# A change to a kernel

A Trainium2 kernel in raw Bass. Each change is traced through the code before it is run; then its result is given, and at the end why.

## The inputs

From the reference program:

~~~python
D_MODEL = 1024
BATCH = 1
SEQ = 256
DEPTH = 1
CHUNK = 64
Q_BLOCK = 128
HEAD_DIM = 64
D_MIX = D_MODEL
SB_HEADS = 8
SB_WIDTH = SB_HEADS * HEAD_DIM
RW_WIDTH = D_MIX - SB_WIDTH
RW_HEADS = RW_WIDTH // HEAD_DIM
DECAY_LORA = 64
AAA_LORA = 64
GATE_LORA = 128
RW_PROJ = 3 * RW_WIDTH + DECAY_LORA + AAA_LORA + GATE_LORA
PROJ_WIDTH = 3 * SB_WIDTH + RW_PROJ
D_FF = 2816
FFN_HALF = 0.5
RMS_EPS = 1e-6
LNX_EPS = 64e-5
GRID_W = 64
CTX_LEN = 256
EPS = 1e-6
N_HEADS = 8
HEAD_DIM_2 = D_MODEL // 16
QK_W = N_HEADS * 2 * HEAD_DIM_2
V_W = N_HEADS * 2 * HEAD_DIM_2
ATTN_SCALE = HEAD_DIM_2 ** -0.5
ROT_FREQS = HEAD_DIM_2 // 4
ROPE_BASE = 10000.0
LAMBDA_STD = 0.1
F_GROUPS = 4
F_GROUP_DIM = D_MODEL // 8
F_W = F_GROUPS * F_GROUP_DIM
Q_OFF = 0
K_OFF = Q_OFF + QK_W
V_OFF = K_OFF + QK_W
F_OFF = V_OFF + V_W
GA_OFF = F_OFF + F_W
GF_OFF = GA_OFF + D_MODEL
PROJ_W = GF_OFF + D_MODEL
N_GROUPS = 4
EXPERTS_PER_GROUP = 4
N_EXPERTS = N_GROUPS * EXPERTS_PER_GROUP
def setup_inputs(seed=0):
    out = dict(first_inputs(seed))
    for name, value in second_inputs(seed + 1).items():
        if name != "x":
            out[name + "_2"] = value
    return out
def setup_inputs(seed=0):
    import zlib
    import numpy as np
    out = dict(_drawn_inputs(seed))
    spreads = {}
    factors = {'sb_q_norm': 3.624,
     'sb_k_norm': 3.914,
     'rw_w2': 5.597,
     'rw_a0': 3.681,
     'rw_k_k': 4.615,
     'rw_k_a': 3.308,
     'rw_ln_w': 3.91,
     'rw_ln_b': 8.0,
     'norm_ffn2': 3.319,
     'b_mod_2': 3.524,
     'norm1_g_2': 8.0,
     'norm2_g_2': 6.545,
     'lam_q1_2': 64.0,
     'lam_k1_2': 64.0,
     'lam_q2_2': 5.192,
     'lam_k2_2': 4.702,
     'subln_g_2': 8.0,
     'b_router_group_2': 8.0,
     'b_router_expert_2': 8.0,
     'final_g_2': 8.106}
    for name, (base, spread) in spreads.items():
        noise = np.random.default_rng([zlib.crc32(name.encode()), seed]).standard_normal(out[name].shape)
        drawn = base * np.exp(spread * noise) if base else spread * noise
        out[name] = __import__('jax').numpy.asarray(drawn.astype(out[name].dtype))
    for name, factor in factors.items():
        out[name] = (out[name] * factor).astype(out[name].dtype)
    return out
~~~

## The kernel

This version passes the check below. Parts that the changes do not touch are left out, as marked.

~~~python
from contextlib import ExitStack
import numpy as np
import concourse.bass as bass
from concourse import mybir
P = 128
F32 = mybir.dt.float32
F32R = mybir.dt.float32r
U32 = mybir.dt.uint32
ACT = mybir.ActivationFunctionType
ALU = mybir.AluOpType
AX_X = mybir.AxisListType.X
T = 256
TT = T // P
D = 1024
KT = D // P
# ... lines 16 to 18 left out
CH = 64
NCH = T // CH
# ... lines 21 to 39 left out
def constant_table():
# ... lines 41 to 50 left out
    strict = (i[:, None] < i[None, :]) * 1.0
# ... lines 52 to 60 left out
    inv = (1.0 / (np.float32(10000.0) ** (np.arange(16, dtype=np.float32) / np.float32(16)))).astype(np.float32)
# ... lines 62 to 69 left out
    kn = 2 * np.pi * (np.outer(tok, tok) % T) / T
    dn = np.stack([np.cos(kn), -np.sin(kn)], 1).reshape(TT, P, 2, T)
    put("dft_n", dn.transpose(1, 0, 2, 3))
    half = (i[:, None] // CH == np.arange(2)[None, :]) * 1.0
# ... lines 74 to 115 left out
            "w_router_group_2", "w_router_expert_2", "w_exp_gate_2", "w_exp_up_2", "w_exp_down_2"]
def build(nc, a, out):
    ctx = ExitStack()
    with ctx:
# ... lines 120 to 131 stand in the diff
            "pe_rms": [("sbo_ms", 2), ("y_mean", 2), ("y_var", 2)],
# ... lines 133 to 142 stand in the diff
                         ("logits_kept_v", 1), ("picked_0", 1), ("rounds", 1),
                         ("gain_kept", 2), ("n6_gained", 3), ("n6_inv", 2)],
            "dve_out": [("sb_out", 4), ("y_centred", 2), ("rw_out", 1)],
            "dve_tail": [("lam_prod", 1), ("head_gain", 1), ("y_four", 2), ("y_mix", 4),
# ... lines 147 to 149 left out
        for what, count, tags in (("ss", 2, ("n1", "n2", "n3", "ctx", "n4", "n5", "n6")),
# ... lines 151 to 168 left out
        def S(name):
            group = base.get(name, (name, 0))[0]
            if group not in sems:
                sems[group] = ctx.enter_context(nc.semaphore(group))
            return sems[group]
        def W(name, n):
            before = base.get(name, (name, 0))[1]
            return S(name), n + before if before else n
# ... lines 177 to 188 left out
        arena, arena_r = with_r("arena", [P, 27 * 1024])
        modc = sb("modc", [P, 48])
        small = sb("small", [P, 72])
        c_pad = sb("c_pad", [P, KT, 32])
        ps = ctx.enter_context(nc.psum_tensor("ps", [P, 8, 512], F32))
        def C(name):
            at, n = CONSTS[name]
            return cst[:, at:at + n]
# ... lines 197 to 199 left out
        def A(blk, n=1024, off=0):
            return arena[:, blk * 1024 + off:blk * 1024 + off + n]
# ... lines 202 to 208 left out
        def cols(n):
# ... lines 210 to 293 left out
        mod_rows = hall[:, 0].rearrange("p k n -> p (k n)")
# ... lines 295 to 309 left out
        arz = A(16, 4096).rearrange("p (q k c j n) -> p q k c j n", q=2, k=4, c=NCH, j=2)
        b_bar, k_bar, bonus = tiles(20), tiles(21), tiles(22)
        vz = A(0, 2048).rearrange("p (q t n) -> p q t n", q=2, t=TT)
        b_tok = A(13).rearrange("p (t n) -> p t n", t=TT)
        k_tok = A(10).rearrange("p (t n) -> p t n", t=TT)
        ab_t, rb_t, ak_t, rk_t = (A(j).rearrange("p (i n) -> p i n", n=CH) for j in (6, 7, 8, 9))
        q_raw, kn = tiles(23), tiles(24)
        v_sb = A(25).rearrange("p (t n) -> p t n", t=TT)
        q_sb = tiles(4)
        sb_a = A(2, 2048).rearrange("p (g h q n) -> p g h q n", g=2, h=2, q=2)
        sb_b = A(5).rearrange("p (h k n) -> p h k n", h=2, k=4)
        z_a = ps[:, 2:6, :].rearrange("p (g h) (q n) -> p g h q n", g=2, q=2)
        z_b = ps[:, 0:2, :].rearrange("p h (k n) -> p h k n", k=4)
        mix = [tiles(26), tiles(2)]
        inv_t, inv_tt, inv_x = (A(j).rearrange("p (i n) -> p i n", n=CH) for j in (23, 11, 15))
        def blocks_of(ap, level, odd):
# ... lines 326 to 332 stand in the diff
        y_rw, y_c, y_n = tiles(15), tiles(24), tiles(4)
        w_end = small[:, 0:16].rearrange("p (k c) -> p k c", k=4)
        halves_ss, half_mean = small[:, 0:4], small[:, 4:6]
        ssum, rstd = small[:, 16:18], small[:, 18:20]
# ... lines 337 to 389 left out
        EPS_COL, LNX_COL = C("eps")[:, 0:1], C("eps")[:, 1:2]
        def banks(b0):
            return ps[:, b0:b0 + 2, :].rearrange("p b (f n) -> p (b f) n", f=2)
# ... lines 393 to 403 left out
        def _(sp):
# ... lines 405 to 440 left out
            for i in range(24):
                vec_, part = divmod(i, 4)
# ... lines 443 to 459 left out
            def load_expert(m, four, u=0):
                w, c = (w_gu[m // 4], m % 4 // 2) if m < 8 else (w_dn, m % 4 // 2)
                src = w.rearrange("(q i) c p k n -> q i c p k n", i=4)[bass.ds(four, 1), 2 * u + m % 2, c, :, :, :].squeeze(0)
# ... lines 463 to 536 left out
        def _(pool):
            pool.memset(first_eps, EPS).then_inc(S("c_zero"), 1)
            pool.memset(c_pad[:, :, :], 0.0).then_inc(S("c_zero"), 1)
            pool.wait_ge(*W("c_zero", 2))
            pool.wait_ge(*W("zeros_read", 1))
            pool.wait_ge(*W("c_silu", 1))
            c0 = VEC_AT["c_2"][0]
            for r in range(2):
                pool.tensor_copy(c_pad[:, :, r], vec[:, c0 + 8 * r:c0 + 8 * r + 8]).then_inc(S("c_padded"), 1)
            pool.wait_ge(*W("w_used", N_FFN1 + 3 * FFC))
# ... lines 547 to 567 stand in the diff
            for j in range(4):
                gates = mod_rows.rearrange("p (v n) -> p v n", n=256)[32 * j:32 * j + 1, 2:6:3, :]
                pool.tensor_tensor(gates, gates, gate_bias[32 * j:32 * j + 1, :, :], ALU.add).then_inc(
                    S("gates_biased"), 1)
            pool.wait_ge(*W("heads_sq", 16))
            pool.memset(c_pad[:, :, :], 0.0).then_inc(S("w_zero"), 1)
        @block.tensor
        def _(pe):
# ... lines 576 to 579 left out
            def mm(out_, lhsT, rhs, start=True, stop=True, group=False):
                return pe.matmul(out_, lhsT, rhs, start=start, stop=stop, skip_group_check=group)
# ... lines 582 to 600 left out
            def outward(tag, bank, w_hi_, w_lo_, by, low_half=None):
                for k0 in range(0, KT, by):
                    ks = range(k0, k0 + by)
                    f_of = lambda w, k, f: w[:, k, f * P:(f + 1) * P]
                    out_ = lambda f: ps[:, bank, f * T:(f + 1) * T]
# ... lines 606 to 627 left out
            def ffn(n0, tag):
                def half(n, bank, it, first=False):
# ... lines 630 to 633 left out
                    if n == N_FFN1 + 1:
                        pe.wait_ge(*W("w_hi", 2))
                        for f in range(2):
                            out_ = ps[:, bank, f * T:(f + 1) * T]
# ... lines 638 to 702 left out
                    m.then_inc(S("w_used"), 1)
            def mod_part(i):
                vec_, part = divmod(i, 4)
# ... lines 706 to 719 stand in the diff
            def mod_turned():
                pe.wait_ge(*W("mod_kept", 3))
                pe.wait_ge(*W("y_centred", 2))
                for q, vec_ in enumerate(MOD_VECTORS[:2]):
                    for h in range(2):
                        pe.transpose(ps[:, 0, q * 256 + h * P:q * 256 + (h + 1) * P],
                                     mod_rows[:, 256 * vec_ + h * P:256 * vec_ + (h + 1) * P], ident)
# ... lines 727 to 733 left out
            pe.wait_ge(*W("c_zero", 2))
# ... lines 735 to 767 left out
            def four(b0, f, sem):
                for k in range(4):
                    m = f(ps[:, b0 + k // 2, (k % 2) * T:(k % 2 + 1) * T], k)
                    if k % 2:
                        m.then_inc(S(sem), 1)
# ... lines 773 to 796 left out
            def by_token(src, b0, sem):
                for t in range(TT):
                    for k in range(4):
                        m = pe.transpose(ps[:, b0 + t, k * P:(k + 1) * P], src[:, k, t * P:(t + 1) * P], ident)
                    m.then_inc(S(sem), 1)
            pe.wait_ge(*W("bonus_v", 1))
# ... lines 803 to 812 left out
            pe.wait_ge(*W("v_tok", 4))
# ... lines 814 to 816 left out
            pe.wait_ge(*W("k_root", 1))
            pe.wait_ge(*W("k_bar", 1))
            by_token(k_bar, 6, "k_turned")
            def gram(src, t, b0, sem):
                for h in range(8):
                    for c in range(2):
                        m = mm(ps[c * CH:(c + 1) * CH, b0 + h // 4, (h % 4) * P:(h % 4 + 1) * P],
                               src[:, h // 2, (2 * t + c) * CH:(2 * t + c + 1) * CH],
                               arz[:, h % 2, h // 2, 2 * t + c, :, :])
                    if h % 4 == 3:
                        m.then_inc(S(sem), 1)
            pe.wait_ge(*W("arz", 4))
# ... lines 829 to 844 stand in the diff
                for h in range(2):
                    rows_ = slice(h * HD, (h + 1) * HD)
# ... lines 847 to 858 stand in the diff
                        mm(z_a[:, g, h, q, P:T], C("neg_ones"), sp_, start=False, group=True)
                        m = mm(z_b[:, h, 2 * g + q, :], C("neg_tri"), sp_, start=False, group=True)
                m.then_inc(S("sb_sum"), 1)
            def sb_values(g):
                for q in range(2):
                    p = 2 * g + q
                    pe.wait_ge(*W("sb_att", 2 * g + 2))
                    for h in range(2):
                        o = ps[h * HD:(h + 1) * HD, 2 + g, q * T:(q + 1) * T]
                        v_ = v_sb[:, :, (2 * p + h) * HD:(2 * p + h + 1) * HD]
# ... lines 869 to 929 stand in the diff
                    o = ps[rows_, 0, h * CH:(h + 1) * CH]
                    if c:
                        mm(o, arz[:, h % 2, h // 2, c, 0, :], state[:, c % 2, h // 2, :], stop=False)
                    m = mm(o, ak_t[:, 8 * t + h, :], vz[:, c % 2, t, h * HD:(h + 1) * HD], start=c == 0)
                m.then_inc(S("rec_rhs"), 1)
                for i in (10 + 4 * c, 11 + 4 * c) if c < 3 else (22,):
                    mod_part(i)
                pe.wait_ge(*W("rhs_kept", c + 1))
                for h in range(8):
                    m = mm(ps[rows_, 1, h * CH:(h + 1) * CH], inv_tt[:, 8 * t + h, :],
                           rhs_z[:, c % 2, h * HD:(h + 1) * HD])
                m.then_inc(S("rec_u"), 1)
                for i in (12 + 4 * c, 13 + 4 * c) if c < 3 else (23,):
                    mod_part(i)
# ... lines 944 to 949 stand in the diff
                        mm(o, b_tok[:, t, h * HD:(h + 1) * HD], u_z[:, c % 2, h * HD:(h + 1) * HD], stop=False)
                        m = mm(o, k_tok[:, t, h * HD:(h + 1) * HD], vz[:, c % 2, t, h * HD:(h + 1) * HD],
                               start=False)
# ... lines 953 to 964 left out
            pe.wait_ge(*W("mod_kept", 3))
# ... lines 966 to 979 left out
            def product(j, group):
# ... lines 981 to 985 left out
                b0 = 6 if j == 3 else 2 * (j % 2)
# ... lines 987 to 1004 left out
            def keys(j, c, sem):
# ... lines 1006 to 1012 left out
                m.then_inc(S(sem), 1)
# ... lines 1014 to 1285 left out
        def _(act):
            def f(out_, in_, func, **kw):
                return act.activation(out_, in_, func, **kw)
            def fetch(func):
                f(small[:, 70:71], EPS_COL, func)
            def norm(tag):
                for t in range(TT):
                    first = tag == "n1"
                    act.wait_ge(*(W(f"x_in{t}", 16) if first else W(norm_after[tag], 2 + t)))
                    if t and not first:
                        half, rest = x[:, t, 0:512], x[:, t, 512:1024]
# ... lines 1297 to 1304 left out
                        f(rstd[:, t:t + 1], halves_ss[:, 1:2], ACT.Sqrt, scale=1.0 / D,
                          bias=half_mean[:, 0:1]).then_inc(S(tag + "_root"), 1)
                    else:
# ... lines 1308 to 1310 left out
                        f(rstd[:, t:t + 1], ssum[:, t:t + 1], ACT.Sqrt, scale=1.0 / D,
                          bias=first_eps if first else EPS_COL).then_inc(S(tag + "_root"), 1)
# ... lines 1313 to 1321 left out
            def split(n, it=None, per=0):
# ... lines 1323 to 1333 left out
                f(hi(n), slot(n), ACT.Copy).then_inc(S("w_hi"), 1)
            act.dma_start(cst[:, 0:early], a["consts"][:, 0:early]).then_inc(S("ident_in"), 16)
            act.dma_start(vec[:, :], a["vectors"]).then_inc(S("vec_in"), 16)
            act.wait_ge(*W("c_zero", 1))
            f(small[:, 70:71], first_eps, ACT.Sqrt)
            norm("n1")
            for g in range(2):
                act.wait_ge(*(W(f"w_in_slot{N_FFN1 % RING}", 16) if g else W("first_in", 16)))
                f(hi_cols(N_FFN1)[:, 4 * g:4 * g + 4, :], cols(N_FFN1)[:, 4 * g:4 * g + 4, :], ACT.Copy).then_inc(
# ... lines 1343 to 1367 left out
            def high_in(j):
                n = N_WIN + j
                act.wait_ge(*W(f"w_in_slot{n % RING}", 16 * (n // RING + 1)))
                f(win_hi(j), cols(n), ACT.Copy).then_inc(S("win_hi"), 1)
# ... lines 1372 to 1382 left out
            def copy_out(j):
                act.wait_ge(*W("w_used", N_WIN + j + 1))
                bank = ps[:, j % 4, :].rearrange("p (f n) -> p f n", f=2)
# ... lines 1386 to 1393 left out
                if j < 11:
                    o = (q_raw if j < 9 else kn)[:, 2 * ((j - 7) % 2):2 * ((j - 7) % 2) + 2, :]
                else:
                    o = v_sb[:, :, (j - 11) * 256:(j - 10) * 256]
                f(o, bank, ACT.Copy).then_inc(S("win_copied"), 1)
# ... lines 1399 to 1404 stand in the diff
            for k in range(4):
                act.wait_ge(*W("lora_w", k // 2 + 1))
                f(sig_w[:, k, :], ps[:, 4 + k // 2, (k % 2) * T:(k % 2 + 1) * T], ACT.Sigmoid,
                  bias=V("rw_w0", k)).then_inc(S("sig_w"), 1)
            for k in range(4):
                act.wait_ge(*W("lora_a", k // 2 + 1))
                f(av[:, k, :], ps[:, 6 + k // 2, (k % 2) * T:(k % 2 + 1) * T], ACT.Sigmoid,
                  bias=V("rw_a0", k)).then_inc(S("sig_a"), 1)
# ... lines 1413 to 1419 left out
            f(w_end, w_in_.rearrange("p k (c n) -> p k c n", n=CH)[:, :, :, CH - 1], ACT.Copy).then_inc(
# ... lines 1421 to 1425 left out
            for h in range(2):
                act.wait_ge(*W("lora_g", h + 1))
                f(g_rw[:, 2 * h:2 * h + 2, :], ps[:, 4 + h, :].rearrange("p (f n) -> p f n", f=2),
                  ACT.Copy).then_inc(S("g_copied"), 1)
# ... lines 1430 to 1433 left out
            f(sq, banks(6), ACT.Sqrt, scale=float(HD)).then_inc(S("kk_norm"), 1)
# ... lines 1435 to 1449 left out
            f(sb_sq_q, banks(4), ACT.Sqrt, bias=EPS_COL).then_inc(S("q_root"), 1)
            copy_out(10)
            act.wait_ge(*W("win_copied", 11))
            f(sb_sq_k, kn, ACT.Square).then_inc(S("k_sq"), 1)
            for t in range(TT):
                act.wait_ge(*W("b_turned", t + 1))
                f(b_tok[:, t, :], ps[:, 4 + t, :], ACT.Copy).then_inc(S("b_tok"), 1)
            copy_out(11)
            act.wait_ge(*W("k_ms", 2))
            f(sb_sq_k, banks(6), ACT.Sqrt, bias=EPS_COL).then_inc(S("k_root"), 1)
            copy_out(12)
            act.wait_ge(*W("arz", 4))
# ... lines 1462 to 1516 stand in the diff
                act.wait_ge(*W("u_zero", 1))
                f(rhs_z[rows_, c % 2, :], ps[rows_, 0, :], ACT.Copy).then_inc(S("rhs_kept"), 1)
                act.wait_ge(*W("rec_y", c + 1))
                f(y_rw[:, :, c * CH:(c + 1) * CH], ps[:, 2 + c % 2, 0:256].rearrange("p (k n) -> p k n", k=4),
                  ACT.Copy).then_inc(S("y_kept"), 1)
                if c == 1:
                    keep_mod(1)
# ... lines 1524 to 1528 left out
            f(y_n, banks(2), ACT.Sqrt, bias=LNX_COL).then_inc(S("y_root"), 1)
# ... lines 1530 to 1533 left out
            act.wait_ge(*W("gates_biased", 4))
# ... lines 1535 to 1541 left out
            for t in range(TT):
# ... lines 1543 to 1545 left out
                f(small[:, 24 + t:25 + t], small[:, 22 + t:23 + t], ACT.Sqrt, scale=1.0 / D,
                  bias=EPS_COL).then_inc(S("ctx_root"), 1)
            def mod(j, k):
                return modc[:, 8 * j + k:8 * j + k + 1]
            def ctx_columns():
                act.wait_ge(*W("mod_cols", 3))
                act.wait_ge(*W("ctx_turned", 4))
                for k in range(4, 8):
                    f(ctx_h[:, k, :], ps[:, 4 + k // 2, (k % 2) * T:(k % 2 + 1) * T], ACT.Identity,
                      scale=mod(5, k), bias=mod(4, k)).then_inc(S("ctx_cols_a"), 1)
                act.wait_ge(*W("ctx_cols_v", 4))
                act.wait_ge(*W("ctx_cols_a", 4))
                f(both_hi[:, 0], ctx_h, ACT.Copy).then_inc(S("ctx_high"), 1)
            def ctx_keys(j):
                act.wait_ge(*W("ctx_part", j + 1))
                f(k_all[:, 2 * j:2 * j + 2, 0:T], ps[:, j, :].rearrange("p (f n) -> p f n", f=2), ACT.Copy).then_inc(
# ... lines 1562 to 1571 left out
            f(both_hi[:, 1], hall[:, 1], ACT.Copy).then_inc(S("n4_high"), 1)
# ... lines 1573 to 1575 left out
            def keep_product(j):
                act.wait_ge(*W("w_used", N_WIN2 + j + 1))
                b0 = 2 * (j % 2) if j < 14 else 0
                if j == 3:
                    b0 = 6
                    f(k_all[:, 2 * j:2 * j + 2, 0:T], ps[:, b0:b0 + 2, 0:T], ACT.Copy)
                if j < 8:
                    if j >= 2:
                        act.wait_ge(*W("roped", j - 1))
                    f(rope_raw[j % 2], halves(3 + j) if j < 3 else ps[:, 6:8, T:2 * T] if j == 3 else halves(b0),
                      ACT.Copy).then_inc(S("w2_copied"), 1)
# ... lines 1587 to 1595 left out
            def attend(h):
                for t in range(TT):
# ... lines 1598 to 1601 left out
                    for i in range(2):
                        f(probs[n % 4][:, i, :], ps[:, 4 + 2 * t + i, :], ACT.Exp, scale=HD ** -0.5,
                          bias=small[:, 28 + 2 * t + i:29 + 2 * t + i],
# ... lines 1605 to 1758 left out
        def _(v):
            steps = [0]
            def link(ins):
                steps[0] += 1
                ins.then_inc(S("v_step"), 1)
                v.wait_ge(*W("v_step", steps[0]))
            stt, ts, tt = v.scalar_tensor_tensor, v.tensor_scalar, v.tensor_tensor
# ... lines 1766 to 1780 left out
            def norm_cols(tag, gain, shift=None, b0=0, c=1):
                for k in range(4):
                    v.wait_ge(*W(tag + "_turned", k // 2 + 1))
                    src = ps[:, b0 + k // 2, (k % 2) * T:(k % 2 + 1) * T]
# ... lines 1785 to 1827 left out
            for g in range(2):
                part = slice(4 * g, 4 * g + 4)
# ... lines 1830 to 1889 left out
            v.wait_ge(*W("reset_mask", 1))
# ... lines 1891 to 1916 left out
            stt(kk, kk, 1.0, sq, ALU.mult, ALU.mult).then_inc(S("kk_unit"), 1)
# ... lines 1918 to 1928 left out
            for j, src, scale, w in ((0, kk, "neg_half", w_ex), (1, xr, "half", w_in_)):
                for q in range(2):
                    stt(arz[:, q, :, :, j, :].rearrange("p k c n -> p (k c) n"), chunks(src),
                        C(scale)[:, q:q + 1], chunks(w), ALU.mult, ALU.mult).then_inc(S("arz"), 1)
# ... lines 1933 to 1935 left out
            stt(bonus, banks(4), float(HD), xv, ALU.mult, ALU.mult).then_inc(S("bonus_v"), 1)
# ... lines 1937 to 1940 left out
            stt(q_sb, q_raw, small[:, 20:21], sb_sq_q, ALU.mult, ALU.mult).then_inc(S("q_ready"), 1)
            v.wait_ge(*W("arz", 4))
            for t in range(TT):
                v.wait_ge(*W("v_turned", t + 1))
                for q in range(2):
                    ts(vz[:, q, t, :], ps[:, 6 + t, :], C("half")[:, q:q + 1], None, ALU.mult).then_inc(
# ... lines 1947 to 1961 stand in the diff
                v.wait_ge(*W("sb_ln", j + 1))
                link(stt(o, z, 0.0, o, ALU.max, ALU.add))
                tt(masked, masked, C("causal")[:, 0:P].unsqueeze(1).broadcast_to([P, masked.shape[1], P]),
                   ALU.mult).then_inc(S("sb_sp"), 1)
            def sb_exponent(g):
                v.wait_ge(*W("sb_sum", g + 1))
                stt(by_head(sb_a[:, g]), by_head(z_a[:, g]), 0.0, add[:, 0:T].unsqueeze(1).broadcast_to([P, 4, T]),
                    ALU.min, ALU.add).then_inc(S("sb_expo"), 1)
                for h in range(2):
# ... lines 1971 to 2015 stand in the diff
                v.wait_ge(*W("rec_u", c + 1))
                v.wait_ge(*W("u_zero", 1))
                v.tensor_copy(u_z[rows_, c % 2, :], ps[rows_, 1, :]).then_inc(S("u_kept"), 1)
# ... lines 2019 to 2143 left out
            by_head = heads_rms.rearrange("p (t h) -> p t h", t=TT)
# ... lines 2145 to 2399 left out
~~~

## The check

Each version is built for the chip and then run in the instruction-level simulator with its race detector on. The run must end, and the outputs must be finite and agree with the reference within bounds. A version can fail by a data race, a semaphore race, a deadlock, NaN or inf, wrong values, a read of memory that it has not written, or a refusal by the build. The simulator fills memory that was never written with NaN and refuses most reads of bytes that still belong to an earlier tile.

## Change 1, to the kernel above

~~~diff
--- before.py
+++ after.py
@@ -120,12 +120,12 @@
         shared = {
             "act_mix": [("tanh_w", 1), ("sig_g", 1), ("sig_w", 4), ("sig_a", 4), ("decays", 3), ("w_end", 1),
                         ("kk_sq", 1), ("g_copied", 2), ("kk_norm", 1), ("q_sq", 1), ("q_root", 1), ("k_sq", 1),
-                        ("b_tok", 2), ("k_root", 1), ("k_tok", 2)],
+                        ("b_tok", 2), ("k_root", 1), ("k_tok", 2), ("rb_raw", 2), ("k_raw", 4)],
             "act_rms": [("sbo_sq", 2), ("sb_kept", 1), ("sbo_root", 1), ("y_sq", 2), ("y_root", 1)],
             "act_tail": [("dft_mid", 4), ("gates_sig", 2), ("y_mix_hi", 4),
                          ("route_c0", 1), ("route_exp", 2), ("xn_hi", 1)],
             "act_sums": [("sb_ln", 3), ("sb_att", 4)],
-            "dve_sums": [("sb_size", 1), ("sb_sp", 3), ("sb_expo", 4)],
+            "dve_sums": [("sb_sp", 3), ("sb_expo", 4)],
             "pe_mix": [("lora_w", 2), ("lora_a", 2), ("lora_g", 2), ("kk_ms", 2), ("bonus_sum", 2),
                        ("q_ms", 2), ("v_turned", 2), ("b_turned", 2), ("k_ms", 2), ("k_turned", 2),
                        ("gram_b", 4), ("gram_k", 4)],
@@ -133,10 +133,11 @@
             "pe_tail": [("dft_1", 4), ("dft_2", 2), ("route_bias", 1), ("logits_t", 2), ("logits", 1), ("places", 2), ("moe_sum", 4),
                         ],
                         "dve_mix": [("cum", 2), ("kk_raw", 4), ("bonus_prod", 1), ("kk_unit", 1), ("b_bar", 1), ("k_bar", 1),
-                        ("arz", 4), ("bonus_v", 1), ("q_ready", 1), ("v_tok", 4), ("kn", 1), ("gram_b_masked", 8),
-                        ("gram_k_masked", 8)],
-            "pool_all": [("c_zero", 2), ("c_padded", 2), ("reset_ones", 1), ("reset_mask", 1), ("inv_init", 2),
-                         ("level_a", 12), ("u_zero", 1), ("gates_biased", 4), ("w_zero", 1)],
+                        ("arz", 4), ("bonus_v", 1), ("q_ready", 1), ("v_tok", 4), ("gram_b_masked", 4),
+                        ("kn", 1)],
+            "pool_all": [("c_zero", 2), ("c_padded", 2), ("reset_ones", 1), ("reset_mask", 1), ("inv_0", 4),
+                         ("level_a", 5), ("u_zero", 1), ("gates_biased", 4), ("w_zero", 1)],
+            "pool_rec": [("rec_masked", 3), ("x_zero", 1)],
             "act_once": [("first_hi", 1), ("c_silu", 1), ("ctx_high", 1), ("n4_high", 1), ("lam_exp", 1), ("heads_root", 1),
                          ("logits_kept_a", 1), ("final_a", 1)],
             "dve_once": [("first_lo", 2), ("mu_rest", 1), ("q_gain", 1), ("ctx_lo", 1), ("n4_lo", 1),
@@ -326,7 +327,7 @@
             return ap.rearrange("p (b two n) -> p b two n", two=2, n=2 ** level)[:, :, odd, :]
         def blocks_of_8(ap, level, odd):
             return ap.rearrange("p i (b two n) -> p i b two n", two=2, n=2 ** level)[:, :, :, odd, :]
-        level_a = [A(j).rearrange("p (i n) -> p i n", n=CH) for j in (20, 21)]
+        level_a = [A(j).rearrange("p (i n) -> p i n", n=CH) for j in (21, 20)]
         rhs_z, u_z = (A(j).rearrange("p (q n) -> p q n", q=2) for j in (20, 21))
         state = A(23, 512).rearrange("p (b k n) -> p b k n", b=2, k=4)
         state_sum = A(23, 256, 512).rearrange("p (k n) -> p k n", k=4)
@@ -547,21 +548,35 @@
             pool.memset(r_scan, 1.0).then_inc(S("reset_ones"), 1)
             pool.wait_ge(*W("reset_ones", 1))
             pool.memset(r_scan.rearrange("p (c n) -> p c n", n=CH)[:, :, 0:1], 0.0).then_inc(S("reset_mask"), 1)
-            pool.wait_ge(*W("gram_b_masked", 8))
-            for m in (inv_t, inv_tt):
-                pool.tensor_copy(m, C("eye_st").unsqueeze(1).broadcast_to([P, 16, CH])).then_inc(S("inv_init"), 1)
-            for level in range(6):
-                if level == 1:
-                    pool.wait_ge(*W("gram_k", 4))
-                for t in range(TT):
-                    if level >= 2:
-                        pool.wait_ge(*W("inv_x", 2 * (level - 2) + t + 1))
-                        pool.wait_ge(*W("tt_added", 2 * (level - 2) + t + 1))
-                    s8 = slice(8 * t, 8 * t + 8)
-                    pool.tensor_tensor(level_a[level % 2][:, s8, :], ab_t[:, s8, :],
-                                       C("levels")[:, level * CH:(level + 1) * CH].unsqueeze(1).broadcast_to(
-                                           [P, 8, CH]), ALU.mult).then_inc(S("level_a"), 1)
-            pool.wait_ge(*W("inv_x", 12))
+            def mask_of(name, n, level=0):
+                return C(name)[:, level * CH:(level + 1) * CH].unsqueeze(1).broadcast_to([P, n, CH])
+            def level_mask(level):
+                if level >= 3:
+                    pool.wait_ge(*W("inv_x", level - 2))
+                pool.tensor_tensor(level_a[level % 2], ab_t, mask_of("levels", 16, level), ALU.mult).then_inc(
+                    S("level_a"), 1)
+            def rec_mask(m, name):
+                pool.tensor_tensor(m, m, mask_of(name, 16), ALU.mult).then_inc(S("rec_masked"), 1)
+            for t in range(TT):
+                s8 = slice(8 * t, 8 * t + 8)
+                pool.wait_ge(*W("gram_b_masked", 2 * t + 2))
+                pool.tensor_tensor(inv_tt[:, s8, :], ab_t[:, s8, :], mask_of("levels", 8), ALU.mult).then_inc(
+                    S("inv_0"), 1)
+                pool.wait_ge(*W("inv_0", 2 * t + 1))
+                pool.tensor_tensor(inv_tt[:, s8, :], inv_tt[:, s8, :], mask_of("eye_st", 8), ALU.add).then_inc(
+                    S("inv_0"), 1)
+            pool.wait_ge(*W("gram_b", 4))
+            level_mask(1)
+            pool.wait_ge(*W("rb_raw", 2))
+            rec_mask(rb_t, "incl")
+            pool.wait_ge(*W("k_raw", 4))
+            level_mask(2)
+            rec_mask(ak_t, "strict")
+            rec_mask(rk_t, "incl")
+            pool.memset(inv_x[:, :, CH // 2:CH], 0.0).then_inc(S("x_zero"), 1)
+            for level in range(3, 6):
+                level_mask(level)
+            pool.wait_ge(*W("inv_x", 5))
             pool.memset(A(20, 2048), 0.0).then_inc(S("u_zero"), 1)
             pool.wait_ge(*W("mod_kept", 3))
             pool.wait_ge(*W("gate_bias", 64))
@@ -706,14 +721,14 @@
                 weight(N_WMOD + i)
                 if i == 0:
                     pe.wait_ge(*W("c_padded", 2))
-                    pe.wait_ge(*W("gram_k_masked", 8))
-                if i == 16:
+                    pe.wait_ge(*W("k_raw", 4))
+                if i == 8:
                     pe.wait_ge(*W("mod_kept", 1))
                 w = slot(N_WMOD + i).rearrange("p (k n) -> p k n", k=2)
                 at_ = 256 * (vec_ % 2)
                 for k in range(2):
                     for j in range(4):
-                        m = mm(ps[32 * j:32 * j + 32, 6 + vec_ // 2 % 2, at_:at_ + 256], c_pad[:, 2 * part + k, :],
+                        m = mm(ps[32 * j:32 * j + 32, 7 - vec_ // 4, at_:at_ + 256], c_pad[:, 2 * part + k, :],
                                w[:, k, 256 * j:256 * j + 256], start=part == 0 and k == 0,
                                stop=part == 3 and k == 1, group=True)
                 m.then_inc(S("w_used"), 1)
@@ -829,16 +844,19 @@
             pe.wait_ge(*W("win_copied", 13))
             gram(b_bar, 0, 0, "gram_b")
             gram(b_bar, 1, 2, "gram_b")
-            pe.wait_ge(*W("q_ready", 1))
-            pe.wait_ge(*W("kn", 1))
             pe.wait_ge(*W("k_tok", 2))
             pe.wait_ge(*W("b_tok", 2))
             gram(k_bar, 0, 4, "gram_k")
             gram(k_bar, 1, 6, "gram_k")
             def sb_scores(p):
                 g, q = divmod(p, 2)
-                if q == 0:
-                    pe.wait_ge(*(W("gram_k_masked", 4) if g else W("gram_b_masked", 8)))
+                if p == 0:
+                    pe.wait_ge(*W("q_ready", 1))
+                    pe.wait_ge(*W("kn", 1))
+                    pe.wait_ge(*W("gram_b_masked", 4))
+                    pe.wait_ge(*W("rb_raw", 2))
+                if p == 2:
+                    pe.wait_ge(*W("k_raw", 2))
                 for h in range(2):
                     rows_ = slice(h * HD, (h + 1) * HD)
                     mm(z_a[:, g, h, q, :], kn[rows_, p, 0:P], q_sb[rows_, p, :], start=q == 0, group=True)
@@ -847,12 +865,12 @@
                     m = mm(z_b[:, h, p, :], kn[rows_, p, P:T], q_sb[rows_, p, P:T], start=p == 0, group=True)
                 m.then_inc(S("sb_z"), 1)
             def sb_sums_a(g):
-                pe.wait_ge(*W("sb_sp", 2 * g + 1))
+                pe.wait_ge(*W("sb_sp", g + 1))
                 for q in range(2):
                     for h in range(2):
                         mm(z_a[:, g, h, q, :], C("neg_tri"), sb_a[:, g, h, q, :], start=False, group=True)
             def sb_sums_b(g):
-                pe.wait_ge(*(W("sb_expo", 2) if g else W("sb_sp", 2)))
+                pe.wait_ge(*(W("sb_expo", 2) if g else W("sb_sp", 3)))
                 for q in range(2):
                     for h in range(2):
                         sp_ = sb_b[:, h, 2 * g + q, :]
@@ -869,61 +887,66 @@
                         mm(o, v_[:, 0, :], sb_a[:, g, h, q, :], group=True)
                         m = mm(o[:, P:T], v_[:, 1, :], sb_b[:, h, p, :], start=False, group=True)
                 m.then_inc(S("sb_o"), 1)
-            def inv(level, t, what):
-                if what == "x":
-                    pe.wait_ge(*W("level_a", 2 * level + t + 1))
-                    if level:
-                        pe.wait_ge(*W("t_added", 2 * level + t - 1))
-                for h in range(8):
-                    i = 8 * t + h
-                    w, r, bank = {"x": (level_a[level % 2], inv_t, t if level else 7), "t": (inv_tt, inv_x, 4 + t),
-                                  "tt": (inv_x, inv_tt, 4 + t)}[what]
+            def inv_sums(level):
+                pe.wait_ge(*W("k_raw", 4))
+                pe.wait_ge(*W("level_a", level))
+                pe.wait_ge(*W("t_added", level))
+                for i in range(16):
                     for q in range(2):
                         half = slice(q * CH, (q + 1) * CH)
-                        if what == "x":
-                            m = mm(ps[half, bank, h * CH:(h + 1) * CH], w[half, i, :], r[half, i, :])
+                        m = mm(ps[half, 6, i * 32:(i + 1) * 32], level_a[level % 2][half, i, :],
+                               blocks_of(inv_t[half, i, :], level, 0))
+                m.then_inc(S("inv_x"), 1)
+            def inv_update(level):
+                pe.wait_ge(*W("x_kept", level))
+                pe.wait_ge(*(W("tt_added", level - 1) if level > 1 else W("inv_0", 4)))
+                if level == 5:
+                    pe.wait_ge(*W("x_zero", 1))
+                for i in range(16):
+                    for q in range(2):
+                        half = slice(q * CH, (q + 1) * CH)
+                        out_ = ps[half, 6, i * 32:(i + 1) * 32]
+                        if level < 5:
+                            m = mm(out_, inv_tt[half, i, :], inv_x[half, i, 0:32])
                         else:
-                            m = mm(ps[half, bank, h * CH // 2:(h + 1) * CH // 2], w[half, i, :],
-                                   blocks_of(r[half, i, :], level, int(what == "tt")))
-                m.then_inc(S("inv_" + what), 1)
+                            m = mm(out_, inv_x[half, i, :], blocks_of(inv_tt[half, i, :], level, 1))
+                m.then_inc(S("inv_t"), 1)
             for p in range(4):
                 sb_scores(p)
-            for i in range(4):
-                mod_part(i)
-            pe.wait_ge(*W("inv_init", 2))
-            inv(0, 0, "x")
+            mod_part(0)
+            inv_sums(1)
+            mod_part(1)
+            inv_update(1)
+            mod_part(2)
+            mod_part(3)
+            inv_sums(2)
             mod_part(4)
+            inv_update(2)
+            sb_sums_a(0)
+            sb_sums_a(1)
+            inv_sums(3)
             mod_part(5)
-            pe.wait_ge(*W("t_added", 1))
-            inv(0, 1, "x")
+            inv_update(3)
+            sb_sums_b(0)
             mod_part(6)
-            sb_sums_a(0)
-            sb_sums_b(0)
-            mod_part(7)
-            sb_sums_a(1)
+            inv_sums(4)
             sb_sums_b(1)
             sb_values(0)
+            inv_update(4)
+            mod_part(7)
+            sb_values(1)
+            inv_sums(5)
             pe.wait_ge(*W("sb_expo", 4))
-            inv(1, 0, "x")
-            sb_values(1)
-            inv(1, 1, "x")
             pe.wait_ge(*W("sbo_sq", 2))
             four(4, lambda o, k: mm(o, head_mean, sq[:, k, :]), "sbo_ms")
             mod_part(8)
+            inv_update(5)
             mod_part(9)
-            pe.wait_ge(*W("sbo_root", 1))
-            for level in range(1, 6):
-                if level > 1:
-                    for t in range(TT):
-                        inv(level, t, "x")
-                for t in range(TT):
-                    pe.wait_ge(*W("x_kept", 2 * level + t - 1))
-                    pe.wait_ge(*W("tt_added", 2 * level + t - 1))
-                    inv(level, t, "t" if level < 5 else "tt")
+            pe.wait_ge(*W("rec_masked", 3))
             for c in range(NCH):
                 t, base = c // 2, (c % 2) * CH
                 rows_ = slice(base, base + CH)
-                pe.wait_ge(*W("tt_added", 12))
+                pe.wait_ge(*W("tt_added", 5))
                 if c:
                     pe.wait_ge(*W("state", c))
                 for h in range(8):
@@ -944,6 +967,7 @@
                 pe.wait_ge(*W("u_kept", c + 1))
                 if c == 0:
                     pe.wait_ge(*W("sb_kept", 1))
+                    pe.wait_ge(*W("sbo_root", 1))
                 if c < NCH - 1:
                     for h in range(8):
                         o = ps[(h % 2) * HD:(h % 2 + 1) * HD, 4, (h // 2) * HD:(h // 2 + 1) * HD]
@@ -1399,6 +1423,7 @@
             copy_out(0)
             high_in(5)
             act.wait_ge(*W("shifted", 1))
+            act.preload_act_table_set("sigmoid_and_others")
             f(t_w[0:64, :], x_wa[0:64, :], ACT.Tanh).then_inc(S("tanh_w"), 1)
             f(s_g, x_g, ACT.Sigmoid).then_inc(S("sig_g"), 1)
             copy_out(1)
@@ -1462,55 +1487,71 @@
             for t in range(TT):
                 act.wait_ge(*W("k_turned", t + 1))
                 f(k_tok[:, t, :], ps[:, 6 + t, :], ACT.Copy).then_inc(S("k_tok"), 1)
+            act.preload_act_table_set("natural_log_exp_and_others")
             bias_at = ROW_AT["b_mod_2"][0]
             gate_rows = a["rows"][:, bias_at:bias_at + 6 * D].rearrange("o (g v n) -> o g v n", g=2, v=3)
             for j in range(4):
                 act.dma_start(gate_bias[32 * j:32 * j + 1, :, :],
                               gate_rows[:, :, 2, 256 * j:256 * (j + 1)]).then_inc(S("gate_bias"), 16)
+            def gram_part(b0, w):
+                return ps[:, b0:b0 + 2, :].rearrange("p b (i w n) -> p (b i) w n", w=2, n=CH)[:, :, w, :]
+            for t in range(TT):
+                act.wait_ge(*W("gram_b_masked", 2 * t + 2))
+                f(rb_t[:, 8 * t:8 * t + 8, :], gram_part(2 * t, 1), ACT.Copy).then_inc(S("rb_raw"), 1)
+            for t in range(TT):
+                act.wait_ge(*W("gram_k", 2 * t + 2))
+                for w, m in ((0, ak_t), (1, rk_t)):
+                    f(m[:, 8 * t:8 * t + 8, :], gram_part(4 + 2 * t, w), ACT.Copy).then_inc(S("k_raw"), 1)
+            def sb_abs(j, z, part):
+                f(part, z, ACT.Abs).then_inc(S("sb_abs"), 1)
             def sb_exp(j, part):
+                act.wait_ge(*W("sb_abs", j + 1))
                 f(part, part, ACT.Exp, scale=-1.0).then_inc(S("sb_exp"), 1)
             def sb_log(j, part):
                 act.wait_ge(*W("sb_exp", j + 1))
                 f(part, part, ACT.Ln, bias=1.0).then_inc(S("sb_ln"), 1)
+            def keep_sums(level):
+                act.wait_ge(*W("inv_x", level))
+                if level > 1:
+                    act.wait_ge(*W("inv_t", level - 1))
+                f(inv_x[:, :, 0:32], ps[:, 6, :].rearrange("p (i n) -> p i n", n=32), ACT.Copy).then_inc(
+                    S("x_kept"), 1)
             def sb_weights(g):
                 for j, part in enumerate((sb_a[:, g], sb_b[:, :, 2 * g:2 * g + 2, :])):
                     act.wait_ge(*W("sb_expo", 2 * g + j + 1))
                     f(part, part, ACT.Exp).then_inc(S("sb_att"), 1)
             def keep_mod(b):
                 act.wait_ge(*W("w_used", N_WMOD + 8 * (b + 1)))
-                f(mod_rows[:, 512 * b:512 * (b + 1)], ps[:, 6 + b % 2, :], ACT.Copy).then_inc(S("mod_kept"), 1)
-            act.wait_ge(*W("sb_z", 2))
-            f(sb_a[:, 0], z_a[:, 0], ACT.Abs).then_inc(S("sb_abs"), 1)
-            act.wait_ge(*W("sb_abs", 1))
-            sb_exp(0, sb_a[:, 0])
-            act.wait_ge(*W("sb_z", 4))
-            f(sb_b, z_b, ACT.Abs).then_inc(S("sb_abs"), 1)
-            act.wait_ge(*W("sb_abs", 2))
-            sb_exp(1, sb_b)
-            act.wait_ge(*W("sb_size", 1))
-            sb_exp(2, sb_a[:, 1])
-            sb_log(0, sb_a[:, 0])
-            sb_log(1, sb_b)
-            sb_log(2, sb_a[:, 1])
-            sb_weights(0)
-            sb_weights(1)
-            for j in range(2):
+                f(mod_rows[:, 512 * b:512 * (b + 1)], ps[:, (7, 7, 6)[b], :], ACT.Copy).then_inc(S("mod_kept"), 1)
+            def square_out(j):
                 act.wait_ge(*W("sb_o", j + 1))
                 f(sq[:, 2 * j:2 * j + 2, :], ps[:, 2 + j, :].rearrange("p (f n) -> p f n", f=2),
                   ACT.Square).then_inc(S("sbo_sq"), 1)
+            act.wait_ge(*W("sb_z", 2))
+            sb_abs(0, z_a[:, 0], sb_a[:, 0])
+            sb_exp(0, sb_a[:, 0])
+            act.wait_ge(*W("sb_z", 4))
+            sb_abs(1, z_a[:, 1], sb_a[:, 1])
+            keep_sums(1)
+            sb_exp(1, sb_a[:, 1])
+            sb_log(0, sb_a[:, 0])
+            sb_log(1, sb_a[:, 1])
+            sb_abs(2, z_b, sb_b)
+            sb_exp(2, sb_b)
+            keep_sums(2)
+            sb_log(2, sb_b)
+            keep_sums(3)
+            sb_weights(0)
+            keep_sums(4)
+            sb_weights(1)
+            fetch(ACT.Sqrt)
+            square_out(0)
+            square_out(1)
+            keep_mod(0)
+            keep_sums(5)
             f(mix[0], banks(2), ACT.Copy).then_inc(S("sb_kept"), 1)
-            keep_mod(0)
-            for level in range(1, 6):
-                if level == 2:
-                    act.wait_ge(*W("sbo_ms", 2))
-                    f(kn, banks(4), ACT.Sqrt, bias=EPS_COL).then_inc(S("sbo_root"), 1)
-                for t in range(TT):
-                    i = 2 * level + t
-                    act.wait_ge(*W("inv_x", i + 1))
-                    if level > 1:
-                        act.wait_ge(*W("inv_t", i - 3))
-                    f(inv_x[:, 8 * t:8 * t + 8, :], ps[:, t, :].rearrange("p (i n) -> p i n", n=CH),
-                      ACT.Copy).then_inc(S("x_kept"), 1)
+            act.wait_ge(*W("sbo_ms", 2))
+            f(kn, banks(4), ACT.Sqrt, bias=EPS_COL).then_inc(S("sbo_root"), 1)
             for c in range(NCH):
                 rows_ = slice((c % 2) * CH, (c % 2 + 1) * CH)
                 act.wait_ge(*W("rec_rhs", c + 1))
@@ -1947,15 +1988,12 @@
                         S("v_tok"), 1)
             v.wait_ge(*W("k_root", 1))
             link(v.reciprocal(sb_sq_k, sb_sq_k))
+            v.wait_ge(*W("w_end", 1))
+            for j in range(4):
+                v.wait_ge(*W("gram_b", j + 1))
+                tt(ab_t[:, 4 * j:4 * j + 4, :], ps[:, j, :].rearrange("p (i w n) -> p i w n", w=2, n=CH)[:, :, 0, :],
+                   C("strict").unsqueeze(1).broadcast_to([P, 4, CH]), ALU.mult).then_inc(S("gram_b_masked"), 1)
             stt(kn, kn, V("sb_k_norm"), sb_sq_k, ALU.mult, ALU.mult).then_inc(S("kn"), 1)
-            v.wait_ge(*W("w_end", 1))
-            for sem, ab, rb, b0 in (("gram_b", ab_t, rb_t, 0), ("gram_k", ak_t, rk_t, 4)):
-                for j in range(4):
-                    v.wait_ge(*W(sem, j + 1))
-                    src = ps[:, b0 + j, :].rearrange("p (i w n) -> p i w n", w=2, n=CH)
-                    for w, o, mask in ((0, ab, "strict"), (1, rb, "incl")):
-                        tt(o[:, 4 * j:4 * j + 4, :], src[:, :, w, :],
-                           C(mask).unsqueeze(1).broadcast_to([P, 4, CH]), ALU.mult).then_inc(S(sem + "_masked"), 1)
             by_head = lambda m: m.rearrange("p h q n -> p (h q) n")
             add = C("causal_add")
             def sb_softplus(j, z, o, masked):
@@ -1971,45 +2009,41 @@
                     m = stt(sb_b[:, h, 2 * g:2 * g + 2, :], z_b[:, h, 2 * g:2 * g + 2, :], 0.0,
                             add[:, T:T + P].unsqueeze(1).broadcast_to([P, 2, P]), ALU.min, ALU.add)
                 m.then_inc(S("sb_expo"), 1)
-            def first_level(t):
-                s8 = slice(8 * t, 8 * t + 8)
-                v.wait_ge(*W("inv_x", t + 1))
-                tt(inv_t[:, s8, :], inv_t[:, s8, :], ps[:, 7, :].rearrange("p (i n) -> p i n", n=CH),
-                   ALU.add).then_inc(S("t_added"), 1)
-                tt(inv_tt[:, s8, :], inv_tt[:, s8, :], level_a[0][:, s8, :], ALU.add).then_inc(S("tt_added"), 1)
-            v.wait_ge(*W("sb_z", 4))
-            link(v.tensor_copy(by_head(sb_a[:, 1]), by_head(z_a[:, 1])))
-            stt(by_head(sb_a[:, 1]), by_head(z_a[:, 1]), -1.0, by_head(sb_a[:, 1]), ALU.mult, ALU.max).then_inc(
-                S("sb_size"), 1)
-            first_level(0)
+            by_rows = lambda m: m.rearrange("p i n -> p (i n)")
+            def add_update(level):
+                update = ps[:, 6, :].rearrange("p (i b n) -> p i b n", i=16, n=2 ** level)
+                v.wait_ge(*W("inv_t", level))
+                if level < 5:
+                    cols = blocks_of_8(inv_t, level, 0)
+                    tt(cols, cols, update, ALU.add).then_inc(S("t_added"), 1)
+                else:
+                    cols = blocks_of_8(inv_tt, level, 1)
+                    tt(cols, cols, update, ALU.add).then_inc(S("tt_added"), 1)
+            def turn_t(level):
+                v.wait_ge(*W("t_added", level + 1))
+                v.transpose(by_rows(inv_tt), by_rows(inv_t)).then_inc(S("tt_added"), 1)
+            v.wait_ge(*W("inv_0", 4))
+            v.transpose(by_rows(inv_t), by_rows(inv_tt)).then_inc(S("t_added"), 1)
+            add_update(1)
+            turn_t(1)
             sb_softplus(0, by_head(z_a[:, 0]), by_head(sb_a[:, 0]), by_head(sb_a[:, 0])[:, :, 0:P])
-            sb_softplus(1, by_head(z_b), by_head(sb_b), by_head(sb_b))
-            sb_softplus(2, by_head(z_a[:, 1]), by_head(sb_a[:, 1]), by_head(sb_a[:, 1])[:, :, 0:P])
+            sb_softplus(1, by_head(z_a[:, 1]), by_head(sb_a[:, 1]), by_head(sb_a[:, 1])[:, :, 0:P])
+            add_update(2)
+            turn_t(2)
+            sb_softplus(2, by_head(z_b), by_head(sb_b), by_head(sb_b))
+            add_update(3)
             sb_exponent(0)
+            turn_t(3)
             sb_exponent(1)
-            first_level(1)
+            add_update(4)
+            turn_t(4)
+            add_update(5)
             def sb_out(k):
                 v.wait_ge(*W("sbo_root", 1))
                 v.wait_ge(*W("sb_kept", 1))
                 link(v.reciprocal(kn[:, k, :], kn[:, k, :]))
                 stt(mix[0][:, k, :], mix[0][:, k, :], V("sb_out_norm", k), kn[:, k, :], ALU.mult,
                     ALU.mult).then_inc(S("sb_out"), 1)
-            by_rows = lambda m: m.rearrange("p i n -> p (i n)")
-            for level in range(1, 6):
-                for t in range(TT):
-                    i = 2 * level + t
-                    s8 = slice(8 * t, 8 * t + 8)
-                    update = ps[:, 4 + t, 0:256].rearrange("p (i b n) -> p i b n", i=8, n=2 ** level)
-                    if level < 5:
-                        v.wait_ge(*W("inv_t", i - 1))
-                        cols = blocks_of_8(inv_t[:, s8, :], level, 0)
-                        tt(cols, cols, update, ALU.add).then_inc(S("t_added"), 1)
-                        v.wait_ge(*W("t_added", i + 1))
-                        v.transpose(by_rows(inv_tt[:, s8, :]), by_rows(inv_t[:, s8, :])).then_inc(S("tt_added"), 1)
-                    else:
-                        v.wait_ge(*W("inv_tt", t + 1))
-                        cols = blocks_of_8(inv_tt[:, s8, :], level, 1)
-                        tt(cols, cols, update, ALU.add).then_inc(S("tt_added"), 1)
             sb_out(0)
             for c in range(NCH):
                 rows_ = slice((c % 2) * CH, (c % 2 + 1) * CH)
~~~

### Trace

1. Hunks in order.
 - Groups: `act_mix` gains `rb_raw` 2 and `k_raw` 4. `dve_sums` loses `sb_size`. `dve_mix` has `gram_b_masked` 4, then `kn`. `pool_all` has `inv_0` 4 and `level_a` 5. `pool_rec` is new.
 - `level_a` blocks become (21, 20).
 - Pool: builds `inv_tt`, level masks, recurrence masks, and a memset of half of `inv_x`.
 - PE: `mod_part` moves to banks 7, 7, 6. Gram waits move. Scores and sums get new waits. `inv_sums`/`inv_update` use bank 6. The schedule is new, and the `sbo_root` wait moves to c == 0.
 - ACT: two `preload_act_table_set` calls, raw gram copies, and a new softplus/inverse order.
 - DVE: masks only `ab_t`, `kn` comes later, `inv_t` comes from a transpose, and the interleaving is new.

2. Do the shared semaphores count in issue order?
 - ACT issues `k_tok` 2, `rb_raw` 2, `k_raw` 4, which is the list order.
 - DVE issues `v_tok`, four `gram_b_masked`, then `kn`, matching its list.
 - Pool issues `inv_0` 4, then `level_a` for levels 1, 2, 3, 4, 5, then `u_zero`. `pool_rec` gets rb, ak, rk, then `x_zero` (absolute 4).
 - DVE gives `sb_sp` 3 before `sb_expo` 4. ACT gives `sb_ln` 3 before `sb_att` 4, and `sbo_sq` 2, `sb_kept`, `sbo_root` in order. All agree.

3. Raw gram copies and bank collisions. DVE reads bank j for `ab_t`; ACT reads banks 2t and 2t+1 only after `gram_b_masked` 2t+2, so both DVE reads are over. For k, ACT reads 4+2t and 5+2t after `gram_k` 2t+2, and DVE no longer touches them. The view `p b (i w n) -> p (b i) w n` merges steps 512 and 128 with i = 4, which is regular. `gram(k_bar, 0, 4)` and `gram(k_bar, 1, 6)` overwrite banks 4..7. Their readers were `b_tok`, `k_tok` and, earlier on ACT, `q_root` and `k_root`; `k_tok` 2 and `b_tok` 2 cover these. The DVE readers `bonus_v` and `v_tok` are waited for earlier on PE.

4. Scores. z_a g=0 is banks 2,3; g=1 is 4,5; z_b is 0,1. p=0 waits `gram_b_masked` 4 and `rb_raw` 2, so banks 0..3 are drained. p=2 waits `k_raw` 2, which is both copies of t=0, banks 4,5. `q_ready` and `kn` are waited for at p=0, so the operands exist.

5. Could the later `kn` read stale or overwritten bytes? It reads `sb_sq_k` after `ab_t` (block 6) is written, and Pool may already write `inv_tt` (block 11), ACT blocks 7..9 and Pool half of block 15. Blocks 2, 3, 5 would be safe, since they are written after `sb_z`. The definition of `sb_sq_k` is left out, so this stays open. `kn` is block 24 and `q_raw` is 23, whose DVE reader comes before the transpose into `inv_t`, with the `v_step` wait of `link(v.reciprocal(sb_sq_k, sb_sq_k))` between them.

6. Level 0. `inv_tt = ab * levels[0] + eye`, with a wait on `inv_0` 2t+1 between the two Pool steps. The old form added `level_a[0]` to the identity, the same value. `inv_t` is then the DVE transpose of it. The Trainium skill's "VectorE: DVE Perf Modes" says that this transpose handles 32×32 blocks independently. Levels 0..4 live inside 32-wide diagonal blocks, so it is exact, off-diagonal blocks being zero. Level 5 is not transposed but added straight to `inv_tt`.

7. Compact sums. `inv_sums(level)` uses `blocks_of(inv_t, level, 0)`, 32 columns; 16 × 32 fills bank 6 exactly. The dropped odd columns of X are zero, since T has no odd-column entry in even rows at that level. For levels 1..4, `mm(out_, inv_tt, inv_x[0:32])` gives T·X. At level 5 the even block is columns 0..31, so compact and full positions coincide; `lhsT` is all 64 columns, and columns 32..63 are zero by the memset, awaited with `x_zero`. Its product lands in the odd columns of `inv_tt`. The update view at level 1 is [128,16,16,2] on both sides, and at level 5 [128,16,1,32].

8. Bank 6 and the inverse counters.
 - `t_added`: transpose gives 1, `add_update(1..4)` give 2..5. `inv_sums(l)` waits l, so the previous DVE read of bank 6 is over (l=1: 1; l=3: 3; l=5: 5).
 - `inv_update(l)` waits `x_kept` l, ACT's read, and `tt_added` l-1 (at level 1, `inv_0` 4 instead); `turn_t(l)` gives `tt_added` l. The final count is 5, as the recurrence waits.
 - ACT overwrites `inv_x` only after `inv_t` l-1.
 - `turn_t(l)` waits `t_added` l+1, so the same-engine read after write is guarded.

9. Level masks. Level 1 goes to block 20 (`b_bar`) after `gram_b` 4; level 2 goes to 21 (`k_bar`) after `k_raw` 4. Level 3 reuses 20 after `inv_x` 1, level 4 reuses 21 after 2, level 5 reuses 20 after 3. `u_zero` clears both after `inv_x` 5. In-place masking of rb, ak, rk follows `rb_raw` 2 and `k_raw` 4, and PE waits `rec_masked` 3.

10. Modulation banks. Vectors 0..3 use bank 7 and 4,5 use bank 6. i=0 waits `k_raw` 4. i=8 restarts bank 7 after `mod_kept` 1. Vector 1's start clears written bits of finished vector 0 only, which keeps the data. i=16 enters bank 6 at c=1, after `tt_added` 5, so the inverse is done. `keep_mod(1)` at c=1 needs 16 parts; 14 and 15 were issued after `rec_rhs` of c=1. No bank clash.

11. Softplus. ACT order is z_a0, z_a1, z_b, and DVE's calls 0, 1, 2 use the same order. `sb_sums_a(g)` waits `sb_sp` g+1, `sb_sums_b(0)` waits 3, `sb_sums_b(1)` waits `sb_expo` 2. DVE has finished banks 2,3 and 0,1 before PE's next writes. `sb_values` writes banks 2 and 3 after `sb_att`. `four(4, ...)` writes 4,5 after `sb_expo` 4. The recurrence's banks 0,1 follow that same wait; its bank 4 follows `sbo_root`, bank 2 follows `sb_kept`.

12. Deadlock walk. ACT abs0, exp0, abs1, keep 1; PE update 1; DVE add 1, turn 1; PE sums 2. ACT exp1, log0, log1, abs2, exp2, keep 2; PE update 2; DVE softplus 0,1, add 2. PE a-sums, sums 3; ACT log2, keep 3; PE update 3; DVE softplus 2, add 3; PE b-sum 0, sums 4; DVE exponent 0; ACT weights 0; PE b-sum 1, values 0; ACT keep 4; PE update 4. DVE turn 3, exponent 1, add 4; ACT weights 1; PE values 1, sums 5; ACT squares, `keep_mod(0)`, keep 5; PE `four`, part 8, update 5. Every wait has an earlier supplier.

13. Table preloads. The skill's "ScalarE: Activation LUTs" puts exp and ln in `natural_log_exp_and_others` and makes copy and abs filler in every set, so the choice fits. The method's own acceptance by the build is not shown.

14. Weighing. Ordering, arithmetic and bank use close on printed lines. The riskiest new access is PE's level 5 read of the whole `inv_x`, closed by `pe.wait_ge(*W("x_zero", 1))`. What remains open is the placement of `sb_sq_k` and the former tenants of blocks 11 and 15, on unseen lines. The forecast is a pass.

Verdict before the run: it passes the check (chance of passing: 77 in 100).

### Result

The version passed the check. It also gave the right result on a Trainium2 chip.

## Why change 1 passed

A near version failed with a data race:

~~~text
RaceCondition: Single-core race (core 0)
WRITE(arena) without proper synchronization with prior op READ(arena) which is PE instruction #2073, but this WRITE is only synchronized with PE instructions through #2070.
Prior Instruction I-2576 :  PE Matmult out=[dt.float32@ps_set+2176:[[4096, 64], [1, 128]]] in=[dt.float32@arena_set+18432:[[27648, 128], [1, 128]], dt.float32@arena_set+21504:[[27648, 128], [1, 64]]] start_tensor_calc=True stop_tensor_calc=True tile_size=(128, 64) tile_position=(0, 0) 
[cut]
~~~

From that version to this one:

~~~diff
--- before.py
+++ after.py
@@ -328,5 +328,5 @@
         def blocks_of_8(ap, level, odd):
             return ap.rearrange("p i (b two n) -> p i b two n", two=2, n=2 ** level)[:, :, :, odd, :]
-        level_a = [A(j).rearrange("p (i n) -> p i n", n=CH) for j in (20, 21)]
+        level_a = [A(j).rearrange("p (i n) -> p i n", n=CH) for j in (21, 20)]
         rhs_z, u_z = (A(j).rearrange("p (q n) -> p q n", q=2) for j in (20, 21))
         state = A(23, 512).rearrange("p (b k n) -> p b k n", b=2, k=4)
~~~

The riskiest place is the reuse of blocks 20 and 21 (`b_bar`, `k_bar`) as `level_a` while PE may still read them in `gram`. Pool issues `level_mask(1)` after only `pool.wait_ge(*W("gram_b", 4))`, so all `b_bar` reads are over but the `k_bar` reads may not be. With `for j in (21, 20)`, `level_a[1]` is block 20, which that wait covers. Level 2 writes `level_a[0]`, block 21, after `pool.wait_ge(*W("k_raw", 4))`. ACT raises `k_raw` to 3 and 4 only after `gram_k` has reached 4, which ends the `k_bar` reads.

The near version had `(20, 21)`, so level 1 wrote block 21 behind the `gram_b` wait. The message's prior matmul reads `arena_set+21504`, which is 21 × 1024, 64 wide: `k_bar`. Its other operand, 18432, is `arz` with h % 2 = 1, and its output, `ps_set+2176`, is bank 4 at column 128. That is `gram(k_bar, 0, 4)` at h = 1, c = 0. The message does not name the writer; Pool's level 1 mask is likely. The rule comes from the message: a write needs a wait that covers the earlier read on another engine.

The trace in hindsight. The forecast was right. Step 9 decided it: level 1 goes to block 20 after `gram_b` 4, level 2 to block 21 after `k_raw` 4. Step 14 instead named `x_zero` as the riskiest access. Step 12 is false in one order: "PE update 4. DVE turn 3". `inv_update(4)` waits `tt_added` 3, so `turn_t(3)` comes first; it can, since its own wait is only for `t_added` 4 and `sb_exponent(0)`, ahead of it in DVE's queue, is already supplied, so no cycle arises. Steps 6 and 7 rested on the left-out mask table, step 5 on the left-out placement of `sb_sq_k`, and step 13 left the preload's acceptance open. The pass settles these, and the chip result was right too.

To carry over. When scratch tiles alternate between two blocks that held matmul operands, pair each trip's index with its block and check that the wait before that write covers the last read of that very operand.
